# A change to a kernel

A Trainium2 kernel in raw Bass. Each change is traced through the code before it is run; then its result is given, and at the end why.

## The inputs

From the reference program:

~~~python
D_MODEL = 1024
BATCH = 1
SEQ = 512
DEPTH = 1
SSD_EXPAND = 2
D_INNER = SSD_EXPAND * D_MODEL
SSD_HEAD_DIM = 64
SSD_HEADS = D_INNER // SSD_HEAD_DIM
SSD_GROUPS = 8
SSD_STATE = 128
SSD_CONV = 5
SSD_CHUNK = 128
CONV_DIM = D_INNER + 2 * SSD_GROUPS * SSD_STATE
ATTN_HEAD_DIM = 64
ATTN_Q_HEADS = D_MODEL // ATTN_HEAD_DIM
ATTN_KV_HEADS = 4
ATTN_WIDTH = ATTN_Q_HEADS * ATTN_HEAD_DIM
KV_WIDTH = ATTN_KV_HEADS * ATTN_HEAD_DIM
WINDOW = 128
BLOCK = 128
N_BUCKETS = 32
MAX_DISTANCE = 128
D_FF = 4 * D_MODEL
EPS = 1e-6
IN_SPLITS = (D_INNER, CONV_DIM, 2 * SSD_HEADS, ATTN_WIDTH, KV_WIDTH, KV_WIDTH, 2 * D_MODEL)
N_IN = sum(IN_SPLITS)
N_MEM = 256
MIX_WIDTH = D_MODEL
M_HEADS = 4
M_WIDTH = MIX_WIDTH // 2
M_DV = M_WIDTH // M_HEADS
M_DK = M_DV // 2
CONV_K = 4
CHUNK = 64
F_BIAS_LO = 3.0
F_BIAS_HI = 6.0
A_HEADS = 4
A_DV = 128
A_WIDTH = A_HEADS * A_DV
Q_LORA = 256
KV_LORA = 128
NOPE_DIM = 128
ROPE_DIM = 64
A_QK = NOPE_DIM + ROPE_DIM
ROPE_THETA = 10000.0
X_HEADS = 4
def setup_inputs(seed=0):
    out = dict(first_inputs(seed))
    for name, value in second_inputs(seed + 1).items():
        if name != "x":
            out[name + "_2"] = value
    return out
def setup_inputs(seed=0):
    import zlib
    import numpy as np
    out = dict(_drawn_inputs(seed))
    spreads = {}
    factors = {'d_skip': 2.787,
     'attn_sink': 8.0,
     'norm_mix_g_2': 4.614,
     'conv_b_2': 7.895,
     'b_igate_2': 64.0,
     'm_out_g_2': 8.0,
     'cq_norm_g_2': 8.0,
     'ckv_norm_g_2': 6.325,
     'qk_norm_q_2': 8.0,
     'qk_norm_k_2': 8.0,
     'a_out_g_2': 7.409,
     'norm_x_g_2': 8.0,
     'norm_mem_g_2': 8.0,
     'xq_norm_g_2': 8.0,
     'xk_norm_g_2': 8.0,
     'norm_ffn_g_2': 4.51}
    for name, (base, spread) in spreads.items():
        noise = np.random.default_rng([zlib.crc32(name.encode()), seed]).standard_normal(out[name].shape)
        drawn = base * np.exp(spread * noise) if base else spread * noise
        out[name] = __import__('jax').numpy.asarray(drawn.astype(out[name].dtype))
    for name, factor in factors.items():
        out[name] = (out[name] * factor).astype(out[name].dtype)
    return out
~~~

## The kernel

This version passes the check below. Parts that the changes do not touch are left out, as marked.

~~~python
from contextlib import ExitStack
import numpy as np
import concourse.bass as bass
from concourse import mybir
F32 = mybir.dt.float32
F32R = mybir.dt.float32r
I32 = mybir.dt.int32
ALU = mybir.AluOpType
ACT = mybir.ActivationFunctionType
AX = mybir.AxisListType
P = 128
S = 512
# ... lines 13 to 28 left out
BUCKETS, WINDOW = 32, 128
# ... lines 30 to 37 left out
def build_program(nc, io, out):
    ctx = ExitStack()
    with ctx:
# ... lines 41 to 48 left out
        w_hi = sb("w_hi", [P, 2, 2048], F32R)
        w_lo = sb("w_lo", [P, 2, 2048], F32R)
# ... lines 51 to 54 left out
        banks = [ctx.enter_context(nc.psum_tensor(f"bank{i}", [P, 512], F32)) for i in range(8)]
# ... lines 56 to 75 left out
        def A(off, n):
            return arena[:, off:off + n]
# ... lines 78 to 173 left out
        class Linear:
            made = []
            panels = blocks = 0
            def __init__(self, n, kb, w, offs, src):
                self.n, self.kb, self.w, self.offs, self.src = n, kb, w, offs, src
                self.parts = 1
                self.p0, self.b0, self.nb = Linear.panels, Linear.blocks, len(offs)
                Linear.panels += n
                Linear.blocks += n * len(offs)
# ... lines 183 to 207 left out
        L_ssd_out = tall(io["w_ssd_out"][0], 0, D)
        L_attn, L_gate_attn = [], []
        def gate_panel(b):
            return Linear(1, DB, P, [0], column_panels(w_in, GATE0 + D + b * P, 1, P))
        for g in range(KV_HEADS):
            L_attn.append((Linear(1, DB, 256, [0, 128], column_panels(w_in, Q0 + g * 256, 1)),
                           pair(K0 + g * 64, V0 + g * 64, 64)))
            Linear.blocks += 1
            if g:
                L_gate_attn.append(gate_panel(g - 1))
        for b in range(KV_HEADS - 1, DB):
            L_gate_attn.append(gate_panel(b))
        L_attn_out = full(io["w_attn_out"][0], D)
        L_o = full(io["w_o"][0], D)
        def mlp_linears(w1, w2):
            w1v = rows_of(w1)
            out = []
            for half in range(2):
                out.append((Linear(8, DB, 256, [0, 128], column_panels(w1v, half * 2048, 8)),
                            tall(w2, half * 16, D)))
            return out
        L_mlp = [mlp_linears(io["w_mlp_in"][0], io["w_mlp_out"][0])]
        L_if = Linear(1, DB, 132, [0, 4], lambda i: w_in2[:, :, IF0:IF0 + 132])
        L_m = [Linear(2, DB, 256, [0, 128], column_panels(w_in2, c0, 2)) for c0 in (0, 512, 1024)]
        L_qm = Linear(1, 4, 64, [], lambda i: io["wq_m_2"][0].rearrange("h p e -> p h e"))
        L_km = Linear(1, 4, 64, [], lambda i: io["wk_m_2"][0].rearrange("h p e -> p h e"))
        for L in (L_qm, L_km):
            L.nb = 4
            Linear.blocks += 4
        L_km.b0 = L_qm.b0 + 4
        L_cq = Linear(1, DB, 256, [0, 128], lambda i: w_in2[:, :, CQ0:CQ0 + 256])
        L_ckv = Linear(1, DB, 256, [64, 128], lambda i: w_in2[:, :, IN2 - 256:IN2])
        uq_offs = [o for h in range(A_HEADS) for o in (A_QK * h, A_QK * h + 64)]
        L_uq = Linear(1, 2, 768, uq_offs, lambda i: rows_of(io["w_uq_2"][0]))
        L_ukv = Linear(1, 1, 1024, [128 * j for j in range(8)], lambda i: rows_of(io["w_ukv_2"][0]))
        L_out2 = full(io["w_out_2"][0], D)
        L_kvx = full(io["wkv_x_2"][0], D)
        L_qx = full(io["wq_x_2"][0], 512)
        wo_x = rows_of(io["wo_x_2"][0])
        L_ox = Linear(2, 4, 512, [0, 128, 256, 384], column_panels(wo_x, 0, 2, 512))
        L_mlp.append(mlp_linears(io["w_ff1_2"][0], io["w_ff2_2"][0]))
        raw_landed = [sem("raw_landed0"), sem("raw_landed1")]
        split_hi = sem("split_hi")
        split_ready = sem("split_ready")
        acc_ready = sem("acc_ready")
        acc_free = sem("acc_free")
        const_loaded = sem("const_loaded")
        const_made = sem("const_made")
        stage_done = sem("stage_done")
        x_loaded = sem("x_loaded")
        load_done = sem("load_done")
        out_stored = sem("out_stored")
        bias_stored = sem("bias_stored")
        mem_saved, mem_loaded, mem_hi, mem_lo = sem("mem_saved"), sem("mem_loaded"), sem("mem_hi"), sem("mem_lo")
        bias_loaded = [sem(f"bias_loaded{r}") for r in range(REP)]
        dve_steps = sem("dve_steps")
        def landed_at(panel):
            return 16 * sum(L.parts * len([i for i in range(L.n) if L.p0 + i <= panel and (panel - L.p0 - i) % 2 == 0])
                            for L in Linear.made)
        def last_block(panel):
            for L in Linear.made:
                if L.p0 <= panel < L.p0 + L.n:
                    if L in (L_uq, L_ukv):
                        return L_uq.b0 + 16
                    return L.b0 + (panel - L.p0 + 1) * L.nb
            raise ValueError(panel)
        stage_at = {}
        def stage_end(eng, name):
            n = stage_at.get(name, 0) + 1
            stage_at[name] = n
            eng.drain().then_inc(stage_done, 1)
            eng.wait_ge(stage_done, 3 * n)
        steps = {"dve": 0}
        def dve_link(ins):
            steps["dve"] += 1
            ins.then_inc(dve_steps, 1)
            nc.vector.wait_ge(dve_steps, steps["dve"])
        def counted(semaphore, before):
            return lambda k: (semaphore, before + k + 1)
        def pe_panel(pe, L, i, j0, X, koff=0, ntok=S, only=None, ready=None, ks=None):
            xh, xl = X
            idx = L.p0 + i
            slot = (L.p0 + j0) % 2
# ... lines 291 to 296 stand in the diff
                blk = L.b0 + i * L.nb + j
                bank = banks[(L.b0 + j0 * L.nb + j) % 4]
                if (not isinstance(blk, int) or blk >= 4) and ks[0] == 0:
                    pe.wait_ge(acc_free, blk - 3)
                for k in ks:
                    c = k * L.w + off
                    wh, wl = w_hi[:, slot, c:c + P], w_lo[:, slot, c:c + P]
                    if ready and j == j0 == 0:
                        pe.wait_ge(*ready(k))
                    for n, (a, b) in enumerate(((wh, xh), (wh, xl), (wl, xh))):
                        mm = pe.matmul(bank[:, 0:ntok], a, b[:, koff + k, 0:ntok],
# ... lines 308 to 313 stand in the diff
            pe.wait_ge(split_ready, L.p0 + i + 1)
            for j in range(T // 2):
                if only is not None and j != only:
                    continue
                blk = L.b0 + i * L.nb + j
                pe.wait_ge(acc_free, blk - 3)
                for t in range(2):
                    tok = slice((2 * j + t) * P, (2 * j + t + 1) * P)
                    for k in range(L.kb):
                        wh, wl = (w[:, slot, k * L.w:(k + 1) * L.w] for w in (w_hi, w_lo))
                        for n, (a, b) in enumerate(((xh, wh), (xl, wh), (xh, wl))):
                            mm = pe.matmul(banks[blk % 4][:, t * L.w:(t + 1) * L.w], a[:, k, tok], b,
                                           start=(k == 0 and n == 0), stop=(k == L.kb - 1 and n == 2))
                mm.then_inc(acc_ready, 1)
        def pe_linear(pe, L, X, koff=0, ntok=S, ready=None):
# ... lines 329 to 337 stand in the diff
        def acc(L, b, p0=0, p1=P, n=S):
            return banks[(L.b0 + b) % 4][p0:p1, 0:n]
        warmed = sem("warmed")
        preloads = {"n": 0}
        def preload(act, func):
            if preloads["n"]:
                act.wait_ge(warmed, preloads["n"])
            preloads["n"] += 1
            act.activation(warm[:], one[:], func).then_inc(warmed, 1)
        h_x = (h_hi, h_lo)
        a_x = (a_hi, a_lo)
        a_upper_x = (a_hi[:, 8:16, :], a_lo[:, 8:16, :])
        tp_ready, tp_hi, tp_free = sem("tp_ready"), sem("tp_hi"), sem("tp_free")
        tp_n = {"pe": 0, "act": 0, "dve": 0}
        def pe_to_features(pe, src, tiles, nb, ring=banks[4:8], ready=None, first=0):
            for b in range(first, nb):
                if ready:
                    pe.wait_ge(*ready(b))
                n = tp_n["pe"]
                tp_n["pe"] += 1
                if b >= len(ring):
                    pe.wait_ge(tp_free, n + 1 - len(ring))
                for t in range(tiles):
                    mm = pe.transpose(ring[b % len(ring)][:, t * P:(t + 1) * P], src[:, t, b * P:(b + 1) * P], ident[:])
                mm.then_inc(tp_ready, 1)
        def act_to_features(act, dst, d0, nb, gain, tiles, ring=banks[4:8]):
            for b in range(nb):
                n = tp_n["act"]
                tp_n["act"] += 1
                act.wait_ge(tp_ready, n + 1)
                scale = gain(b) if gain else 1.0
                act.activation(dst[0][:, d0 + b, 0:tiles * P], ring[b % len(ring)][:, 0:tiles * P], ACT.Copy,
                               scale=scale).then_inc(tp_hi, 1)
        def dve_to_features(dve, dst, d0, nb, gain, tiles, ring=banks[4:8]):
            for b in range(nb):
                n = tp_n["dve"]
                tp_n["dve"] += 1
                dve.wait_ge(tp_hi, n + 1)
                src = ring[b % len(ring)][:, 0:tiles * P]
                hi = dst[0][:, d0 + b, 0:tiles * P].bitcast(F32)
                lo = dst[1][:, d0 + b, 0:tiles * P]
                if gain:
                    ins = dve.scalar_tensor_tensor(lo, src, gain(b), hi, ALU.mult, ALU.subtract)
                else:
                    ins = dve.tensor_tensor(lo, src, hi, ALU.subtract)
                ins.then_inc(tp_free, 1)
        rs_sum, rs_var, rs_sqrt, rs_x = sem("rs_sum"), sem("rs_var"), sem("rs_sqrt"), sem("rs_x")
        rs_n = {"act": 0, "dve": 0}
        rsx_n = {"pe": 0, "dve": 0}
        ss, var, rstd = small[:, 0:16], small[:, 16:32], small[:, 32:48]
        def act_row_stats(act, pieces, n, landed=None):
            c = rs_n["act"]
            rs_n["act"] += 1
            for i, (src, scratch) in enumerate(pieces):
                if landed:
                    act.wait_ge(landed[i], 16)
                act.activation(scratch, src, ACT.Square, accum_out=ss[:, i:i + 1])
            act.drain().then_inc(rs_sum, 1)
            act.wait_ge(rs_var, c + 1)
            act.activation(rstd[:, 0:n], var[:, 0:n], ACT.Sqrt).then_inc(rs_sqrt, 1)
        def dve_row_stats(dve, n, width, per=1):
            c = rs_n["dve"]
            rs_n["dve"] += 1
            dve.wait_ge(rs_sum, c + 1)
            src = ss[:, 0:n]
            if per > 1:
                dve_link(dve.tensor_reduce(var[:, 0:n], ss[:, 0:n * per].rearrange("p (n k) -> p n k", k=per), AX.X, ALU.add))
                src = var[:, 0:n]
            dve.tensor_scalar(var[:, 0:n], src, 1.0 / width, EPS, ALU.mult, ALU.add).then_inc(rs_var, 1)
            dve.wait_ge(rs_sqrt, c + 1)
            dve_link(dve.reciprocal(rstd[:, 0:n], rstd[:, 0:n]))
        def gain_of(name):
            return lambda b: colv(name, b)
        YA = A(4096, 4096).rearrange("p (b s) -> p b s", b=8)
        eps_col = small[:, 64:65]
        nx_sq, nx_acc, nx_sum, nx_root, nx_hi, nx_lo, nx_add = (sem(f"nx_{k}") for k in ("sq", "acc", "sum", "root", "hi", "lo", "add"))
        NSQ, NACC, NROOT = [A(8192, 512), A(8704, 512)], A(9216, 512), A(9728, 512)
        nx_diag, nx_row, nx_post = sem("nx_diag"), sem("nx_row"), sem("nx_post")
        nstat, NROW = small[:, 104:104 + T], banks[5]
        NORM_AT = {"pre_mlp": 0, "mix2": DB, "norm_x": 2 * DB, "ffn": 3 * DB}
# ... lines 418 to 470 left out
        def unscaled_act(act, gain, ready, dst=h_x, slow=False):
            for b in range(DB):
                act.wait_ge(*ready(b))
# ... lines 474 to 491 left out
        def residual_dve(dve, L, dst, gain):
            for b in range(DB + 1):
                if b < DB:
                    dve.wait_ge(acc_ready, L.b0 + b + 1)
# ... lines 496 to 525 left out
        def start_pe(pe):
            pe.wait_ge(x_scaled, T)
            for b in range(DB + 1):
                if b < DB:
                    pe_to_features(pe, XIN, T, b + 1, first=b)
                if b:
                    pe_panel(pe, L_dt, 0, 0, h_x, ready=counted(tp_free, 0), ks=range(b - 1, b))
# ... lines 533 to 566 left out
        def act_evac(act, L, dst):
            for b in range(L.n * L.nb):
                act.wait_ge(acc_ready, L.b0 + b + 1)
# ... lines 570 to 582 left out
        def dt_stage_pe(pe):
# ... lines 584 to 593 left out
            for n, m in enumerate((m_le[:], m_ge[:], m_gt[:].bitcast(F32), m_lt[:].bitcast(F32))):
# ... lines 595 to 597 left out
        def dt_stage_act(act):
            act.wait_ge(acc_ready, L_dt.b0 + 1)
# ... lines 600 to 677 left out
        def conv_center_act(act, g, b):
            L, j = ssd_block(L_ssd[g], b)
            cb = conv_column(g, b)
            act.wait_ge(acc_ready, L.b0 + j + 1)
# ... lines 682 to 699 left out
        def conv_act(act, g, b):
# ... lines 701 to 705 left out
            else:
                act.wait_ge(acc_ready, L.b0 + j + 1)
# ... lines 708 to 722 left out
        def tok_act(act, g):
            x_ = XTOK[g % 2]
            dsts = (btok, x_[:, :, 0:128], x_[:, :, 128:256])
            for n, (b, bank) in enumerate(TOK):
# ... lines 727 to 759 left out
        def chunk_scores_pe(pe, g, c):
# ... lines 761 to 766 left out
            if g < FAST:
                pairs = [(m[:], DECAYS[u % 2][2 * d + i]) for d, m in enumerate((m_gt, m_lt)) for i in range(2)]
            else:
                pairs = [(m_gt[:].bitcast(F32), RF), (m_lt[:].bitcast(F32), RB)]
            for i, (m, decay) in enumerate(pairs):
# ... lines 772 to 810 left out
        def chunk_masks_pool(pool, g, c):
# ... lines 812 to 817 left out
            for d, m in enumerate((m_le, m_ge)):
# ... lines 819 to 822 left out
        for g in range(GROUPS):
            p = L_ssd[g][2].p0
            for c, k in enumerate((2, 3, 4, 4)):
# ... lines 826 to 874 left out
        def gate_act(act, L, b, dst, c0):
            act.wait_ge(acc_ready, L.b0 + b + 1)
# ... lines 877 to 883 left out
        def ssd_block_pe(pe, g, b):
            if g < GROUPS:
                L, j = ssd_block(L_ssd[g], b)
                (pe_panel if b < 4 else pe_panel_tokens)(pe, L, 0, 0, h_x, only=j)
            else:
                pe_panel(pe, L_gate_ssd, b // 2, b // 2, h_x, only=b % 2)
# ... lines 890 to 993 left out
        def ssd_out_dve(dve):
# ... lines 995 to 1000 left out
            for b in range(DB):
                dve.wait_ge(acc_ready, L_ssd_out.b0 + b + 1)
# ... lines 1003 to 1009 left out
        def unit_memory(off, n=512):
            return [A(off + i * n, n) for i in range(4)], [A(off + (4 + i) * n, n) for i in range(2)]
# ... lines 1012 to 1014 left out
        def attn_pe(pe, units, mem, hooks=None):
            n0 = at_base["pe"]
            at_base["pe"] += len(units)
            def scores(u):
# ... lines 1019 to 1024 left out
                for i, (qT, kT) in enumerate(w["q"]):
                    mm = pe.matmul(score_bank[n % 2][:, 0:w["n"]], qT, kT, start=(i == 0), stop=(i == len(w["q"]) - 1))
                mm.then_inc(at_s, 1)
            def turn(u):
# ... lines 1029 to 1032 left out
                nb = units[u]["n"] // P
                for j in range(nb):
                    mm = pe.transpose(turn_bank[:, j * P:(j + 1) * P], mem[0][n % 4][:, j * P:(j + 1) * P], ident[:])
                mm.then_inc(at_t, 1)
            def weigh(u):
# ... lines 1038 to 1044 left out
                nb = w["n"] // P
                dv = w["v"][0].shape[-1]
                for j in range(nb):
                    mm = pe.matmul(value_bank[:, 0:dv], mem[1][n % 2][:, j * P:(j + 1) * P], w["v"][j], start=(j == 0), stop=(j == nb - 1))
# ... lines 1049 to 1057 left out
        def attn_act(act, units, mem, hooks=None):
            n0 = at_base["act"]
            at_base["act"] += len(units)
            def probs(u):
# ... lines 1062 to 1065 left out
                L = mem[0][n % 4][:, 0:w["n"] + (w["sink"] is not None)]
# ... lines 1067 to 1080 left out
        def attn_dve(dve, units, mem):
            n0 = at_base["dve"]
            at_base["dve"] += len(units)
            def logits(u):
# ... lines 1085 to 1087 left out
                if w["loaded"] is not None:
# ... lines 1089 to 1093 left out
                if w["sink"] is not None:
# ... lines 1095 to 1142 left out
        def window_units():
            units = []
            for g in range(KV_HEADS):
                for r in range(REP):
                    h = g * REP + r
                    p0 = 64 * (r % 2)
                    for n in range(T):
                        k0, k1 = max(0, n - 1) * P, min(T, n + 2) * P
                        j0 = k0 - (n - 1) * P
                        units.append(dict(
                            q=[(QT[g % 2][p0:p0 + 64, r // 2, n * P:(n + 1) * P], KT[g % 2][p0:p0 + 64, k0:k1])],
                            n=k1 - k0, bias=BIAS[:, r, j0:j0 + k1 - k0], scale=HD ** -0.5, low=colv("neg_sink", h), sink=colv("neg_sink", h),
                            v=[VTOK[g % 2][:, kb, :] for kb in range(k0 // P, k1 // P)],
# ... lines 1156 to 1161 left out
        def window_v_pe(pe, g):
# ... lines 1163 to 1166 left out
            mm.then_inc(acc_ready, 1)
        def window_pe(pe):
# ... lines 1169 to 1172 left out
            def parts(u, L, b=0):
                for n in range(DB // PART):
                    hooks[u + n] = [lambda n=n: pe_panel(pe, L, 0, 0, h_x, only=b, ks=range(n * PART, (n + 1) * PART))]
# ... lines 1176 to 1187 left out
            pe_panel(pe, L_gate_attn[DB - 1], 0, 0, h_x)
        def window_q_act(act, g, b):
            L = L_attn[g][0]
            act.wait_ge(acc_ready, L.b0 + b + 1)
            act.activation(QT[g % 2][:, b, :], acc(L, b), ACT.Copy).then_inc(acc_free, 1)
        def window_kv_act(act, g):
            L = L_attn[g][1]
            act.wait_ge(acc_ready, L.b0 + 1)
# ... lines 1196 to 1198 left out
        def window_v_act(act, g):
            L = L_attn[g][1]
            act.wait_ge(acc_ready, L.b0 + 2)
# ... lines 1202 to 1241 left out
        def mix_pe(pe):
            pe_linear(pe, L_attn_out, a_x, ready=counted(tp_free, tp_n["pe"] - DB))
            for i in range(L_o.n):
                pe_panel(pe, L_o, i, i, a_x, koff=8, ready=counted(mix_lo, 0))
# ... lines 1246 to 1254 left out
        def mix_act(act):
# ... lines 1256 to 1261 left out
            for b in range(DB):
                act.wait_ge(acc_ready, L_o.b0 + b + 1)
# ... lines 1264 to 1267 left out
        def mix_dve(dve):
# ... lines 1269 to 1272 left out
            for b in range(DB):
                dve.wait_ge(acc_ready, L_attn_out.b0 + b + 1)
# ... lines 1275 to 1290 left out
        def mlp_pe(pe, k):
            for half in range(2):
# ... lines 1293 to 1295 left out
                else:
                    pe_panel(pe, L1, 0, 0, h_x, ready=normed(("pre_mlp", "ffn")[k]))
                    root_sum_pe(pe)
                    pe_panel(pe, L1, 1, 1, h_x)
                    root_row_pe(pe)
                    with pe.Fori(0, L1.n // 2 - 1) as i:
                        for j in range(2):
                            pe_panel(pe, L1, i * 2 + (2 + j), j, h_x)
                pe_linear(pe, L2, a_x, ready=counted(ml_lo, 32 * k + 16 * half))
            if k == 0:
                root_pe(pe)
        def mlp_act(act, k):
            for half in range(2):
# ... lines 1309 to 1312 left out
                if half:
                    act.wait_ge(acc_ready, L_mlp[k][0][1].b0 + 8)
                for b in range(16):
                    act.wait_ge(acc_ready, L1.b0 + b + 1)
# ... lines 1317 to 1330 left out
        def mlp_dve(dve, k):
            for half in range(2):
# ... lines 1333 to 1337 left out
                if half:
                    dve.wait_ge(acc_ready, L_mlp[k][0][1].b0 + 8)
# ... lines 1340 to 1346 left out
                if half or k:
                    to = YA if k == 0 else xT
                    for b in range(8):
                        dve.wait_ge(acc_ready, L2.b0 + b + 1)
# ... lines 1351 to 1383 left out
        def mlstm_conv_dve(dve):
            L = L_m[0]
            for b in range(4):
                dst = RING[b % 2]
                dve.wait_ge(acc_ready, L.b0 + b + 1)
# ... lines 1389 to 1408 left out
        def vo_act(act):
            for L in L_m[1:]:
                if L is L_m[2]:
                    act.wait_ge(ml["dve"], 3)
                    act.activation(ROW[4], ROW[5], ACT.Exp, scale=-1.0).then_inc(ml["act"], 1)
                for i in range(L.n):
                    for j in range(L.nb):
                        b = i * L.nb + j
                        act.wait_ge(acc_ready, L.b0 + b + 1)
                        for t in range(2):
                            src, row = acc(L, b)[:, t * L.w:(t + 1) * L.w], 2 * j + t
                            scale = nstat[:, row:row + 1]
                            if L is L_m[1]:
# ... lines 1422 to 1426 left out
        def mlstm_pe(pe):
            pe_linear(pe, L_if, h_x, ready=normed("mix2"))
            root_sum_pe(pe)
            pe_panel(pe, L_m[0], 0, 0, h_x)
            root_row_pe(pe)
            pe_panel(pe, L_m[0], 1, 1, h_x)
            for L in L_m[1:]:
                for i in range(L.n):
                    pe_panel_tokens(pe, L, i, i, h_x)
                    if L is L_m[2] and i == 0:
# ... lines 1437 to 1444 left out
            for L in (L_qm, L_km):
                slot = L.p0 % 2
                pe.wait_ge(split_ready, L.p0 + 1)
                for h in range(4):
                    blk = L.b0 + h
                    pe.wait_ge(acc_free, blk - 3)
                    c = (h // 2) * 128
                    for n, (a, b) in enumerate(((w_hi, a_hi), (w_hi, a_lo), (w_lo, a_hi))):
                        mm = pe.matmul(banks[blk % 4][:], a[:, slot, c:c + P], b[:, h, :], start=(n == 0), stop=(n == 2))
                    mm.then_inc(acc_ready, 1)
# ... lines 1455 to 1475 left out
            for b in range(2):
# ... lines 1477 to 1479 left out
                pe_panel(pe, L_cq, 0, 0, h_x, only=b)
# ... lines 1481 to 1485 left out
        def mlstm_arg_dve(dve, h):
            dve.wait_ge(ml["bc"], h + 1)
            blocks = "p (t f) -> p t f"
            dve.tensor_tensor(MDIAG[h % 2].rearrange(blocks, t=T), banks[7][:].rearrange(blocks, t=T),
# ... lines 1490 to 1531 left out
        def mlstm_dve(dve):
# ... lines 1533 to 1535 left out
            for b, (row, bias) in enumerate(((i_, "ib"), (f_, "fb"))):
                dve.wait_ge(acc_ready, L_if.b0 + b + 1)
# ... lines 1538 to 1561 left out
            for L, dst in ((L_qm, QM), (L_km, KM)):
                for h in range(4):
                    dve.wait_ge(acc_ready, L.b0 + h + 1)
# ... lines 1565 to 1660 left out
        def latent_units():
            units = []
            for h in range(A_HEADS):
                for n in range(T):
                    nk = (n + 1) * P
                    sl = slice(n * P, (n + 1) * P)
                    units.append(dict(q=[(QN[:, h, sl], KN[:, h, 0:nk]), (QR[RR, h, sl], KR[RR, 0:nk])], n=nk,
                                      bias=cmask[:, (3 - n) * P:S], scale=A_QK ** -0.5, low=3e38, sink=None, loaded=None,
                                      v=[VL[:, h, kb, :] for kb in range(n + 1)], out=OA[:, n, h * P:(h + 1) * P],
# ... lines 1670 to 1672 left out
        def sums_pe(pe, col, squares, p0=0, tiles=T):
            for t in range(tiles):
                for i, sq in enumerate(squares):
# ... lines 1676 to 1689 left out
        def scale_dve(dve, n, outs, p0=0, tiles=T):
# ... lines 1691 to 1708 left out
        def latent_pe(pe):
            pe.wait_ge(la["sq"], 2)
            sums_pe(pe, 0, [SQ4[:, 0, :], SQ4[:, 1, :]])
            pe_panel(pe, L_ckv, 0, 0, h_x, only=0, ks=range(0, 4))
            rows_pe(pe, 0)
            pe_panel(pe, L_ckv, 0, 0, h_x, only=0, ks=range(4, DB))
            pe_panel(pe, L_ckv, 0, 0, h_x, only=1)
            pe.wait_ge(sp_lo, 6)
            pe.wait_ge(split_ready, L_uq.p0 + 1)
# ... lines 1718 to 1739 left out
            for i in range(4, len(LATENT_BLOCKS)):
                if i == 8:
                    pe.wait_ge(sp_lo, 7)
                    pe.wait_ge(split_ready, L_ukv.p0 + 1)
# ... lines 1744 to 1754 left out
            for b in range(4):
                pe_panel(pe, L_out2, b // 2, b // 2, a_x, only=b % 2, ks=range(0, 4))
# ... lines 1757 to 1761 left out
        def latent_block(pe, i):
            kind, h = LATENT_BLOCKS[i]
            blk = L_uq.b0 + i
            pe.wait_ge(acc_free, blk - 3)
            if kind in ("qn", "qr"):
                L, k0, off = L_uq, 8, uq_offs[2 * h + (kind == "qr")]
            else:
                L, k0, off = L_ukv, 10, 256 * h + 128 * (kind == "v")
            for k in range(L.kb):
                c = k * L.w + off
                wh, wl = w_hi[:, L.p0 % 2, c:c + P], w_lo[:, L.p0 % 2, c:c + P]
                for n, (a, b) in enumerate(((wh, a_hi), (wh, a_lo), (wl, a_hi))):
                    mm = pe.matmul(banks[blk % 4][:], a, b[:, k0 + k, :], start=(k == 0 and n == 0), stop=(k == L.kb - 1 and n == 2))
            mm.then_inc(acc_ready, 1)
# ... lines 1776 to 1780 left out
        def latent_square_act(act, i, L, b, src, p0=0):
            act.wait_ge(acc_free, L.b0 + b + 1)
            act.activation(SQ4[p0:P, i, :], src, ACT.Square).then_inc(la["sq"], 1)
        def latent_act(act):
# ... lines 1785 to 1798 left out
            for i, (kind, h) in enumerate(LATENT_BLOCKS):
# ... lines 1800 to 1807 left out
                act.wait_ge(acc_ready, L_uq.b0 + i + 1)
# ... lines 1809 to 1821 left out
        def latent_in_dve(dve, L, b, dst, p0=0):
            dve.wait_ge(acc_ready, L.b0 + b + 1)
            dve.tensor_tensor(dst, acc(L, b, p0, P), RROW[p0:P], ALU.mult).then_inc(acc_free, 1)
        def latent_dve(dve):
# ... lines 1826 to 1840 left out
            for i, (kind, h) in enumerate(LATENT_BLOCKS):
                bank = banks[(L_uq.b0 + i) % 4]
                if kind == "v":
                    dve.wait_ge(acc_ready, L_uq.b0 + i + 1)
# ... lines 1845 to 1867 left out
        def rope_pool(pool):
            pool.wait_ge(split_ready, L_out2.p0 + 2)
# ... lines 1870 to 1878 left out
        def memory_pool(pool):
            memory = MEMB.rearrange("p (b s) -> p b s", b=DB)
            pool.wait_ge(mem_loaded, 16)
            pool.wait_ge(acc_ready, L_ckv.b0 + 2)
# ... lines 1883 to 1909 left out
        def cross_units():
            return [dict(q=[(XQ[:, h, n * P:(n + 1) * P], XK[:, h, :])], n=N_MEM, bias=cmask[:, 0:N_MEM], scale=X_HD ** -0.5, low=3e38,
                         sink=None, loaded=None, v=[XV[:, kb, h * P:(h + 1) * P] for kb in range(X_TILES)], out=XO[:, n, h * P:(h + 1) * P])
                    for h in range(X_HEADS) for n in range(T)]
        def cross_pe(pe):
            for b in range(4):
                pe_panel(pe, L_out2, b // 2, b // 2, a_x, only=b % 2, ks=range(4, DB), ready=counted(tp_free, tp_n["pe"] - 4 - 4))
            for i in range(2, L_out2.n):
                pe_panel(pe, L_out2, i, i, a_x)
            pe.wait_ge(mem_lo, 1)
            for i in range(L_kvx.n):
                pe_panel(pe, L_kvx, i, i, h_x, ntok=N_MEM)
# ... lines 1922 to 1925 left out
            pe_linear(pe, L_qx, a_upper_x, ready=normed("norm_x"))
# ... lines 1927 to 1940 left out
            for i, (_, tiles) in enumerate(CROSS_ITEMS):
# ... lines 1942 to 1946 left out
        def kvx_act(act, b):
            act.wait_ge(acc_ready, L_kvx.b0 + b + 1)
# ... lines 1949 to 1971 left out
        def cross_dve(dve):
            residual_dve(dve, L_out2, a_upper_x, "norm_x")
            dve.wait_ge(acc_free, L_qx.b0)
            for h in range(X_HEADS):
                dve.wait_ge(acc_ready, L_qx.b0 + h + 1)
# ... lines 1977 to 1998 left out
        def _(sp):
            cols_sync(sp, first_cols, first_cols_loaded)
            for L in Linear.made:
                if L is L_ssd[0][1]:
                    wide_sync(sp)
                    cols_sync(sp, later_cols, const_loaded)
                def load(i, j0):
                    idx = L.p0 + i
                    slot = (L.p0 + j0) % 2
                    if not isinstance(idx, int) or idx >= 2:
                        sp.wait_ge(split_ready, idx - 1)
                    dst = raw[:, slot, 0:L.kb * L.w].rearrange("p (k n) -> p k n", k=L.kb)
                    if L.parts == 1:
                        sp.dma_start(dst, L.src(i)).then_inc(raw_landed[slot], 16)
                    else:
                        for half, src in enumerate(L.src(i)):
                            n = L.w // 2
                            sp.dma_start(dst[:, :, half * n:(half + 1) * n], src).then_inc(raw_landed[slot], 16)
                if L.n >= 4 and L.p0 >= 2:
                    with sp.Fori(0, L.n // 2) as i:
# ... lines 2019 to 2024 left out
        def _(pool):
# ... lines 2026 to 2040 left out
            def beside(panel):
# ... lines 2042 to 2047 left out
                for n, first in enumerate((L_mlp[0][0][0], L_if)):
                    if panel == first.p0 + 2:
                        post_pool(pool, n)
            def split(idx, slot, size, landed, free):
                if isinstance(idx, int):
                    beside(idx)
                pool.wait_ge(raw_landed[slot], landed)
                if free is not None:
                    pool.wait_ge(acc_ready, free)
                w = raw[:, slot, 0:size]
                hi, lo = w_hi[:, slot, 0:size], w_lo[:, slot, 0:size]
                pool.tensor_tensor(hi, w, one[:].broadcast_to([P, size]), ALU.mult).then_inc(split_hi, 1)
                pool.wait_ge(split_hi, idx + 1)
                pool.tensor_tensor(lo, w, hi.bitcast(F32), ALU.subtract).then_inc(split_ready, 1)
            for L in Linear.made:
                size = L.kb * L.w
                def split_panel(i):
                    idx = L.p0 + i
                    split(idx, idx % 2, size, landed_at(idx), last_block(idx - 2) if idx >= 2 else None)
                if L.n >= 6:
# ... lines 2068 to 2070 left out
                    with pool.Fori(0, (L.n - 2) // 2) as q:
                        for j in range(2):
                            i = q * 2 + (2 + j)
                            slot = (L.p0 + j) % 2
                            landed = q * 16 + landed_at(L.p0 + 2 + j)
                            split(i + L.p0, slot, size, landed, q * 2 * L.nb + (L.b0 + (j + 1) * L.nb))
# ... lines 2077 to 2160 left out
def constants():
    rel = np.arange(512) - 256
    n = np.abs(rel)
    nb = BUCKETS // 2
    exact = nb // 2
    far = np.log(np.maximum(n, 1).astype(np.float32) / np.float32(exact)) / np.float32(np.log(WINDOW / exact)) * np.float32(nb - exact)
    large = np.minimum(exact + far.astype(np.int32), nb - 1)
    bucket = np.where(rel > 0, nb, 0) + np.where(n < exact, n, large)
# ... lines 2169 to 2185 left out
~~~

## The check

Each version is built for the chip and then run in the instruction-level simulator with its race detector on. The run must end, and the outputs must be finite and agree with the reference within bounds. A version can fail by a data race, a semaphore race, a deadlock, NaN or inf, wrong values, a read of memory that it has not written, or a refusal by the build. The simulator fills memory that was never written with NaN and refuses most reads of bytes that still belong to an earlier tile. The race detector takes semaphore waits and drains, with what follows from them, as order. Queue order serves between TensorE's matmuls and transposes, except in the row-tile case below; on another engine it does not order a compute instruction's write after an earlier compute instruction's read, whatever the distance. It also counts as data races, when nothing orders them, two engines on one PSUM bank and 32-partition quadrant, reads included; two matmuls from different row tiles of one tiling mode into one bank and quadrant; and two Pool instructions in which different Q7 cores both read or both write the same 16 partitions, the cores being counted from each operand's start partition. A wait on an engine's compute instruction covers its earlier compute instructions. Most reads of SBUF or PSUM bytes last written under another tensor's name are refused, padding included.

## Change 1, to the kernel above

~~~diff
--- before.py
+++ after.py
@@ -291,6 +291,9 @@
             ks = ks or range(L.kb)
             if ks[0] == 0:
                 pe.wait_ge(split_ready, idx + 1)
+            if ready and only is None and j0 == 0 and isinstance(i, int):
+                pe_panel_by_rows(pe, L, i, X, koff, ntok, ready)
+                return
             for j, off in enumerate(L.offs):
                 if only is not None and j != only:
                     continue
@@ -308,6 +311,23 @@
                                        start=(k == 0 and n == 0), stop=(k == L.kb - 1 and n == 2))
                 if ks[-1] == L.kb - 1:
                     mm.then_inc(acc_ready, 1)
+        def pe_panel_by_rows(pe, L, i, X, koff, ntok, ready):
+            xh, xl = X
+            blocks = range(L.b0 + i * L.nb, L.b0 + (i + 1) * L.nb)
+            slot = (L.p0 + i) % 2
+            for blk in blocks:
+                if blk >= 4:
+                    pe.wait_ge(acc_free, blk - 3)
+            for k in range(L.kb):
+                pe.wait_ge(*ready(k))
+                for blk, off in zip(blocks, L.offs):
+                    c = k * L.w + off
+                    wh, wl = w_hi[:, slot, c:c + P], w_lo[:, slot, c:c + P]
+                    for n, (a, b) in enumerate(((wh, xh), (wh, xl), (wl, xh))):
+                        mm = pe.matmul(banks[blk % 4][:, 0:ntok], a, b[:, koff + k, 0:ntok],
+                                       start=(k == 0 and n == 0), stop=(k == L.kb - 1 and n == 2))
+                    if k == L.kb - 1:
+                        mm.then_inc(acc_ready, 1)
         def pe_panel_tokens(pe, L, i, j0, X, only=None):
             xh, xl = X
             slot = (L.p0 + j0) % 2
@@ -329,9 +349,12 @@
             body = 4 // L.nb if L.nb < 4 else 1
             body = max(body, 2)
             if L.n > body and L.n % body == 0:
-                with pe.Fori(0, L.n // body) as i:
+                peeled = body if ready and L.nb == 2 else 0
+                for i in range(peeled):
+                    pe_panel(pe, L, i, i, X, koff, ntok, ready=ready)
+                with pe.Fori(0, (L.n - peeled) // body) as i:
                     for j in range(body):
-                        pe_panel(pe, L, i * body + j, j, X, koff, ntok, ready=ready)
+                        pe_panel(pe, L, i * body + (peeled + j), j, X, koff, ntok, ready=None if peeled else ready)
             else:
                 for i in range(L.n):
                     pe_panel(pe, L, i, i, X, koff, ntok, ready=ready)
~~~

### Trace

**Step 1. The diff, hunk by hunk.**
- Hunk 1, in `pe_panel`, after the `split_ready` wait: a new early exit calls `pe_panel_by_rows` when `ready and only is None and j0 == 0 and isinstance(i, int)`, then returns. It passes `L, i, X, koff, ntok, ready`.
- Hunk 2 adds `pe_panel_by_rows`. It touches `banks[blk % 4]`, `w_hi`/`w_lo` at `(L.p0 + i) % 2`, `acc_free`, the semaphore from `ready(k)`, and `acc_ready`. Its k loop is `range(L.kb)`.
- Hunk 3, in `pe_linear`: with `ready` and `L.nb == 2`, the first `body` panels are peeled out of the `Fori`. The loop then runs `(L.n - peeled) // body` trips at panel `i * body + (peeled + j)`, with `ready=None`.

**Step 2. Which calls take the new exit.** The printed calls of `pe_panel` that pass `ready`:
- `start_pe`: `pe_panel(pe, L_dt, 0, 0, h_x, ready=counted(tp_free, 0), ks=range(b - 1, b))`. `only` is None, `j0` is 0 and `i` is the int 0, so it is taken.
- `mlp_pe`: `pe_panel(pe, L1, 0, 0, h_x, ready=normed(...))`. Taken.
- `mix_pe`: `pe_panel(pe, L_o, i, i, a_x, koff=8, ready=counted(mix_lo, 0))`. Taken for i = 0 only.
- `cross_pe`: `L_out2` with `only=b % 2`. Not taken.
- `pe_linear` with `ready`: taken at j0 = 0 when `i` is a Python int.

One of the calls taken carries `ks`. The exit's condition does not test `ks`, and the helper has no such parameter.

**Step 3. `start_pe` before the change.** Does the partial `ks` matter? The loop is `for b in range(DB + 1)`, with DB = 1024/128 = 8. If b < DB, trip b first runs `pe_to_features(pe, XIN, T, b + 1, first=b)`, which transposes the single block b and increments `tp_ready` once. If b > 0, it then runs the `L_dt` panel for k = b - 1 alone.

In the old body that slice waits `tp_free >= (b - 1) + 1 = b`. At b = 1 that is `tp_free >= 1`, which block 0 alone satisfies, and PE has already issued block 0's transposes. At b = 4 it is `tp_free >= 4`, with blocks 0 to 4 issued. At b = 8 it is `tp_free >= 8`, with all eight issued. Each wait asks only for work already issued, so the old schedule advances.

**Step 4. `start_pe` after the change, first trips.**
- b = 0: block 0 is transposed and `tp_ready` will reach 1. No panel call.
- b = 1: block 1 is transposed and `tp_ready` will reach 2. Then `pe_panel` runs with `ks = range(0, 1)`. `ks[0] == 0`, so it waits `split_ready >= L_dt.p0 + 1`. Next the new condition holds, and `pe_panel_by_rows(pe, L, 0, X, 0, S, ready)` runs.

Inside it, `for k in range(L.kb)` begins each trip with `pe.wait_ge(*ready(k))`, where `counted(tp_free, 0)` gives `(tp_free, k + 1)`:
- k = 0: `tp_free >= 1`, met by block 0.
- k = 1: `tp_free >= 2`, met by block 1.
- k = 2: `tp_free >= 3`. Block 2 has not been transposed. Its `pe.transpose` stands in trip b = 2 of this same PE stream, behind the wait.

**Step 5. Can `tp_free` reach 3 another way?** The printed increments are in `dve_to_features`: `ins.then_inc(tp_free, 1)`, behind `dve.wait_ge(tp_hi, n + 1)`. `tp_hi` is raised in `act_to_features` behind `act.wait_ge(tp_ready, n + 1)`. `tp_ready` is raised by PE's `mm.then_inc(tp_ready, 1)` in `pe_to_features`, the call that has not been reached.

The third `tp_free` therefore needs the third `tp_ready`, which needs PE to pass its wait for the third `tp_free`. The cycle is PE → ACT → DVE → PE. Could earlier users have raised `tp_free`? `counted(tp_free, 0)` counts from zero, and the old body relied on the count k + 1 to mean that `h_x` block k was ready; an earlier surplus would have broken that.

**Step 6. Is `L_dt.kb` large enough to reach k = 2?** The constructor line of `L_dt` is left out. The printed call walks `ks` over `range(0, 1)` to `range(7, 8)`, and the old body signals only when `ks[-1] == L.kb - 1`. `dt_stage_act` waits `acc_ready >= L_dt.b0 + 1`, so one of these slices must signal, and kb is at most 8; since the call walks eight slices, kb is likely 8 and k = 2 is reached.

Could PE run past the wait? The TensorE queue can pull weight loads ahead of matmuls in flight, but the Trainium skill states that matmuls start and complete in program order. The block 2 transposes follow a wait in that stream, so nothing carries them past it.

**Step 7. Does anything fail before that wait?** The preceding instructions are the helper's k = 0 and k = 1 matmuls into `banks[blk % 4]`. The transposes use `banks[4:8]` by the default ring, so the banks are disjoint. Operands are slices of `w_hi`, `w_lo` and `h_x`, the same names and shapes as before, with 512 fp32 columns in one bank. `h_x` blocks 0 and 1 are covered by `tp_free >= 2`. No earlier fault appears.

**Step 8. The remaining places, briefly.** If PE could continue, eight whole panels would run for `L_dt`, each incrementing `acc_ready`. That would put every later block count off by seven, but it lies behind the hang.

For the full-panel calls the helper's order is sound: `start=(k == 0 and n == 0)` opens each block in its own bank, so two groups open at once do not share a zero region, and `acc_free >= blk - 3` is waited on for every block first.

In hunk 3, `nb == 2` gives `body` 2, so peeling two panels uses four blocks. `peeled + j` keeps slot and bank parity, since the inner `j0` of 0 or 1 agrees modulo 2 slots and 4 banks. The peeled panel 0 waits for every `ready(k)`, so dropping `ready` later leaves those reads ordered on PE.

**Step 9. Weighing.** The finding in steps 4 to 6 sits in the program's opening stage and does not depend on timing: PE waits for `tp_free >= 3` while the only route to it runs through transposes placed later in PE's own stream. The surplus `acc_ready` increments would come later. The version is forecast to hang at the `L_dt` panel of `start_pe`.

Verdict before the run: it deadlocks (chance of passing: 3 in 100).

### Result

The version deadlocked.

~~~text
DeadlockException: Deadlock detected!
simulate(): machine quiescent with 56 timeline(s) still parked — deadlock:
  core 0 I-1658: parked on SemWait { wait: SyncWait { sync_type: semaphore, id: 126, ant_name: Some("tp_ready"), wait_mode: sem_ge_imm, wait_value: Some(3), wait_reg: None }, receive_overhead_ns: 8 }
  core 0 I-3802: parked on SemWait { wait: SyncWait { sync_type: semaphore, id: 127, ant_name: Some("tp_hi"), wait_mode: sem_ge_imm, wait_value: Some(3), wait_reg: None }, receive_overhead_ns: 7 }
[cut]
~~~

## Trying a fix

Steps 4 to 6 found this fault. The message's first entry waits for `tp_ready` at 3 and its second for `tp_hi` at 3, the ACT and DVE links of that cycle; PE's own line is cut. The early exit has to refuse calls that carry a partial `ks`, such as `L_dt`'s.

~~~diff
--- before.py
+++ after.py
@@ -292,5 +292,5 @@
             if ks[0] == 0:
                 pe.wait_ge(split_ready, idx + 1)
-            if ready and only is None and j0 == 0 and isinstance(i, int):
+            if ready and only is None and j0 == 0 and isinstance(i, int) and len(ks) == L.kb:
                 pe_panel_by_rows(pe, L, i, X, koff, ntok, ready)
                 return
~~~

With `len(ks) == L.kb` the one-block slices of `L_dt` fall through to the old loop, which waits only for issued blocks and signals once. Calls without `ks` get `range(L.kb)` and keep the new order. The remaining risk is a second fault hidden so far: the first panels of `pe_linear` now wait for all their banks before any matmul, and the peeled loop has new counts where `nb` is 2. Both look sound in the printed lines. Chance of passing: 85 in 100.

The patched version passed the check.

The run confirms that keeping the `L_dt` slices off `pe_panel_by_rows` ends the deadlock and that no second fault was hidden behind it; the patched version was not run on a chip. The patch cures the fault and gives up no part of the change, since those slices already go block by block. The helper and the peeling in `pe_linear` passed together with it, neither tested alone. The printed code shows no other place to mend.

## Why change 1 failed

A wait cannot be met by work queued behind it on the same engine. This rule comes from the code. Before the change the `ks` argument protected these lines: each `L_dt` slice waited for the count of its own block, whose transposes PE had already issued. A chip would likely hang too; the Trainium skill's page on hangs names unsatisfiable semaphore waits as a cause.

The trace in hindsight. Steps 4 and 5 decided it, and both hold. The parked waits settle the doubts of steps 5 and 6 about an earlier surplus and about k = 2 being reached. Step 6 inferred kb = 8 with the constructor of `L_dt` left out; the old signalling condition supports it. The second effect named in step 8, `acc_ready` counts off by seven, follows from eight whole panels in place of one if `L_dt` has one block, which its left-out constructor would show; it was not run, and the patched version does not have it, because its slices signal once.

To carry over. When a helper gains an early exit that replaces its loop, check every caller's optional arguments against it, above all a caller that passes a partial range so as to interleave waits with the work that meets them on the same engine.
